# A change to a kernel

A Trainium2 kernel in raw Bass. Each change is traced through the code before it is run; then its result is given, and at the end why.

## The inputs

From the reference program:

~~~python
D_MODEL = 2048
BATCH = 1
SEQ = 256
DEPTH = 1
DEC_BATCH = 8
DEC_SEQ = 1
PAST_LEN = 2048
PAGE_SIZE = 128
F32 = jnp.float32
HEAD_DIM = 128
RET_HEADS = D_MODEL // (2 * HEAD_DIM)
NSA_HEADS = D_MODEL // (2 * HEAD_DIM)
NSA_KV_HEADS = 2
RET_W = RET_HEADS * HEAD_DIM
NSA_W = NSA_HEADS * HEAD_DIM
KV_W = NSA_KV_HEADS * HEAD_DIM
MIX_W = RET_W + NSA_W
RET_CHUNK = 128
RET_ROPE_THETA = 10000.0
ROPE_THETA = 500000.0
ROT_DIM = HEAD_DIM // 4
CMP_BLOCK = 64
SEL_TOPK = 16
WINDOW = 512
WIN_Q_BLOCK = 128
SEL_Q_BLOCK = 64
N_GROUPS = 4
EXPERTS_PER_GROUP = 8
N_EXPERTS = N_GROUPS * EXPERTS_PER_GROUP
EXPERT_TOPK = 2
D_EXPERT = 512
MOE_BLOCK = 128
LN_EPS = 1e-5
GN_EPS = 1e-5
NEG = -1e30
DEEPNORM_ALPHA = (2 * DEPTH) ** 0.25
DEEPNORM_BETA = (8 * DEPTH) ** -0.25
SPLITS = (RET_W, RET_W, RET_W, RET_W, NSA_W, KV_W, KV_W, KV_W, KV_W, KV_W, KV_W, NSA_HEADS * 3)
IN_W = sum(SPLITS)
kernel_name = 'retnet_nsa_hymba_hmoe_deepnorm_step'
~~~

The reference program's inputs, by name, type and shape:

~~~text
x_prompt: float32 [1, 256, 2048]
x_sample: float32 [8, 1, 2048]
cache_cmp_k: float32 [1, 160, 128, 2, 128]
cache_cmp_v: float32 [1, 160, 128, 2, 128]
cache_sel_k: float32 [1, 160, 128, 2, 128]
cache_sel_v: float32 [1, 160, 128, 2, 128]
cache_win_k: float32 [1, 8, 512, 2, 128]
cache_win_v: float32 [1, 8, 512, 2, 128]
state_ret: float32 [1, 8, 8, 128, 128]
page_table: int32 [8, 16]
w_in: float32 [1, 2048, 6680]
w_cmp_k: float32 [1, 64, 128]
w_cmp_v: float32 [1, 64, 128]
ret_gn_g: float32 [1, 1024]
w_o: float32 [1, 2048, 2048]
ln1_g: float32 [1, 2048]
ln1_b: float32 [1, 2048]
w_group: float32 [1, 2048, 4]
b_group: float32 [1, 4]
w_expert: float32 [1, 2048, 32]
b_expert: float32 [1, 32]
w_gate: float32 [1, 32, 2048, 512]
w_up: float32 [1, 32, 2048, 512]
w_down: float32 [1, 32, 512, 2048]
ln2_g: float32 [1, 2048]
ln2_b: float32 [1, 2048]
~~~

## The kernel

This version passes the check below. Parts that the changes do not touch are left out, as marked.

~~~python
from contextlib import ExitStack
import numpy as np
import concourse.bass as bass
from concourse import mybir
F32 = mybir.dt.float32
I32 = mybir.dt.int32
ALU = mybir.AluOpType
F32R = mybir.dt.float32r
ACT = mybir.ActivationFunctionType
AX_X = mybir.AxisListType.X
P = 128
D = 2048
KT = D // P
NP_TOK, NS_TOK = 256, 8
T = NP_TOK + NS_TOK
TOK = ((0, 128), (128, 128), (256, 8))
DH = 128
H = 8
KV = 2
# ... lines 20 to 24 left out
CHUNK = 512
# ... lines 26 to 30 left out
NG, EPG, NE, DE = 4, 8, 32, 512
BS = 64
NOVER = 2 * T // BS
NB = NE + NOVER
FAR = 65536.0
SCALE = DH ** -0.5
ALPHA = 2.0 ** 0.25
# ... lines 38 to 44 left out
def _layout(parts):
    at, places = 0, {}
# ... lines 47 to 53 left out
def constants():
# ... lines 55 to 61 left out
    (cr, sr), (cn, sn) = _rope_table(places, DH, 10000.0), _rope_table(places, DH // 4, 500000.0)
    twice = lambda t: np.concatenate([t.T, t.T], 0)
    crossed = np.concatenate([sr.T, -sr.T], 0)
    half = np.arange(16)
# ... lines 66 to 80 left out
    last = slot == BS - 1
# ... lines 82 to 98 left out
    row = np.arange(64)
# ... lines 100 to 114 left out
class Counter:
    def __init__(self, eng, sem):
        self.eng, self.sem, self.base, self.k, self.i, self.per = eng, sem, 0, 0, None, 0
    def enter(self, i, per):
        self.base, self.k, self.i, self.per = self.base + self.k, 0, i, per
    def leave(self, turns):
        assert self.k == self.per, (self.k, self.per)
        self.base, self.k, self.i = self.base + self.per * turns, 0, None
    def value(self):
        return self.base + self.k if self.i is None else self.i * self.per + (self.base + self.k)
    def link(self, ins):
        ins.then_inc(self.sem, 1)
        self.k += 1
        self.eng.wait_ge(self.sem, self.value())
class Memory:
    pass
def view(base, first, *dims):
    v = base[:, first:first + int(np.prod(dims))]
    if len(dims) == 1:
        return v
    names = "abcd"[:len(dims)]
    return v.rearrange(f"p ({' '.join(names)}) -> p {' '.join(names)}", **dict(zip(names, dims)))
class Taker:
    def __init__(self, base, first, end):
        self.base, self.at, self.end = base, first, end
    def __call__(self, *dims):
        v = view(self.base, self.at, *dims)
        self.at += int(np.prod(dims))
        assert self.at <= self.end, (self.at, self.end)
        return v
RING, PROJ = 0, 20480
WORK = PROJ + 2 * IN_W
KVC = WORK + 7168
CONST = KVC + 1024
MISC = CONST + 3200
XT0 = 47816
END = XT0 + KT * T
KEEP = 850
SLOT = 4 * CHUNK
# ... lines 154 to 160 stand in the diff
    c + 2 * DH * r for r in range(4) for c in (RQ, RK, RV, RG))
N_TILES = 2 * len(GROUP_COLS)
Q_TILE, R_TILE = 12, 20
FRONT_SLOTS = 6
G_Q, G_RQ, G_RK, G_KV5, G_KVW, G_RV, G_RG = range(7)
N_WIN = 6
def phase_f(nc, a, o, m, sem):
    arena, ps, ft, cst = m.arena, m.ps, m.xt, m.cst
    _, CP = constants()[0]
    c_ = lambda n, r=P: cst[0:r, CP[n][0]:CP[n][0] + CP[n][1]]
    ident = c_("ident")
    take = Taker(arena, 0, KVC)
    ring = take(FRONT_SLOTS, KT, DH)
    x = take(KT, T)
    gath, wsl = take(16, KV * DH), take(16, DH)
    wrep = take(2, DH)
    w_gl, gl_sb = take(KT, 32), take(T)
    tok = take(6, 2, KV * DH)
    cw = take(2, 2, KV * DH)
    kt, ck_t, v_t = take(2, KV, T), take(KV, T), take(2, NP_TOK)
# ... lines 181 to 184 left out
    mx, nm, sm, rc = (take(2, 2, 3) for _ in range(4))
# ... lines 186 to 193 left out
    stats, agg, rstd = take(2, 2, 6), take(2, 2, 2), take(2, 2)
    gn_t = take(H)
    page_of, half_of, gather_row, eighth = (take(n).bitcast(I32) for n in (2, 8, 8, NS_TOK))
    s_t, rows = m.s_t, m.rows
# ... lines 198 to 203 left out
    S = {n: sem(n) for n in names.split()}
# ... lines 205 to 214 left out
    with nc.Block() as block:
        @block.sync
        def _(sp):
            for part in (0, 1):
                sp.dma_start(x[:, 8 * part:8 * part + 8, :],
                             a["x_t"].rearrange("p (k t) -> p k t", k=KT)[:, 8 * part:8 * part + 8, :]).then_inc(loaded[part], 16)
            for n in range(N_TILES):
                if n >= FRONT_SLOTS:
                    sp.wait_ge(S["tile_done"], n - FRONT_SLOTS + 1)
                col = GROUP_COLS[n // 2] + DH * (n % 2)
                sp.dma_start(ring[:, n % FRONT_SLOTS], w_in[:, :, col:col + DH]).then_inc(w_full[n % FRONT_SLOTS], 16)
            sp.wait_ge(S["gath_free"], 17)
            sp.wait_ge(S["wsl_free"], 9)
# ... lines 228 to 230 left out
        def _(pool):
            pool.memset(zero, 0.0).then_inc(S["zero_ready"], 1)
            pool.memset(w_gl, 0.0).then_inc(S["zero_ready"], 1)
            for g in (0, 1):
                src = a["page_table"][4 * g:4 * g + 4, :].rearrange("s n -> (s n)").unsqueeze(1).unsqueeze(2)
                pool.dma_start(page_of[:, g:g + 1], src.broadcast_to([64, 2, 1])).then_inc(S["rows_in"], 16)
# ... lines 237 to 243 left out
            for kind in (0, 1):
                for quarter in range(4):
                    pool.wait_ge(S["wsl_free"], 4 * kind + quarter + 1)
                    pool.dma_start(wsl, a[("w_cmp_k", "w_cmp_v")[kind]][quarter * 16:quarter * 16 + 16, :]
                                   .unsqueeze(0).broadcast_to([P, 16, DH])).then_inc(S["wsl_in"], 16)
# ... lines 249 to 264 left out
        def _(act):
# ... lines 266 to 268 left out
            act.dma_start(w_gl[:, :, 0:NGL], a["w_gl"].rearrange("p (k n) -> p k n", k=KT)).then_inc(S["gl_in"], 16)
# ... lines 270 to 277 left out
            def tok_out(p):
                act.wait_ge(S["k_tok"], p + 1)
                A.copy(tok[:, p], ps[:, 2 + p % 2, :].rearrange("p (t c) -> p t c", t=2)).then_inc(S["tok_in"], 1)
# ... lines 281 to 284 left out
            def take_tile(n):
                act.wait_ge(S["tile_done"], n + 1)
                bank = ps[:, n % 2, 0:T]
                if n < 4:
                    A.copy(kt[:, n // 2, n % 2], bank).then_inc(S["a_free"], 1)
                elif n < 6:
                    A.copy(ck_t[:, n % 2], bank).then_inc(S["a_free"], 1)
                elif n < Q_TILE:
# ... lines 293 to 295 left out
                    A.copy(v_t[:, n % 2], bank[:, 0:NP_TOK]).then_inc(S["a_free"], 1)
                elif n < R_TILE:
# ... lines 298 to 300 left out
                    A.copy(q_t[:, i % 3], bank).then_inc(S["a_free"], 1)
                else:
                    r, j = (n - R_TILE) // 8, (n - R_TILE) % 8
                    h = 2 * r + j % 2
                    if j in (4, 5):
# ... lines 306 to 308 left out
                        A.copy(rv_t[:, j % 2], bank[:, 0:NP_TOK]).then_inc(S["a_free"], 1)
                    elif j in (6, 7):
# ... lines 311 to 313 left out
                        A.activation(rg_t[:, j % 2], bank[:, 0:NP_TOK], ACT.Silu).then_inc(S["a_free"], 1)
# ... lines 315 to 323 left out
            def retained(h):
# ... lines 325 to 327 left out
                A.activation(k_dec[:, u], ps[:, 2 + u, 256:512].rearrange("p (t d) -> p t d", t=2), ACT.Copy,
                             scale=c_("k_dec")[:, h:h + 1]).then_inc(S["r_kv"], 1)
            for n in range(N_TILES + 3):
# ... lines 331 to 336 left out
                if n == 10:
                    act.wait_ge(S["c4_ready"], 1)
                    A.copy(kc4, ps[:, 4, 0:8].rearrange("p (k b) -> p k b", k=KV))
                    A.copy(vc4[0:4, :], ps[0:4, 4, 256:512]).then_inc(S["c4_in"], 1)
                if n == 12:
                    act.wait_ge(S["gl_done"], 1)
                    A.copy(gl_sb, ps[:, 4, 0:T]).then_inc(S["gl_ev"], 1)
                if n == 13:
                    act.wait_ge(S["gl_fold"], 1)
                    A.activation(gates, ps[:, 5, 0:64].rearrange("p (t c) -> p t c", t=2)[:, :, 0:NGL], ACT.Sigmoid)
                    A.activation(gate_s[0:NS_TOK], ps[0:NS_TOK, 5, 64:64 + NGL], ACT.Sigmoid).then_inc(S["gates_in"], 1)
                    act.wait_ge(S["gates_in"], 1)
                    act.dma_start(m.ps_g, gate_s[0:NS_TOK]).then_inc(S["gate_out"], 16)
# ... lines 350 to 353 left out
                if Q_TILE + 3 <= n < R_TILE + 3:
                    act.wait_ge(S["n_pt"], n - Q_TILE - 2)
                    A.copy(prob_t[:, 0:512], ps[:, 4, :]).then_inc(S["a_pt"], 1)
# ... lines 357 to 362 left out
                if Q_TILE + 3 <= n < R_TILE + 3:
                    i = n - Q_TILE - 3
                    act.wait_ge(S["n_o"], i + 1)
                    A.copy(ft[:, H + i, 0:NP_TOK], ps[:, 7, 0:NP_TOK]).then_inc(S["n_out"], 1)
                if n >= R_TILE + 6:
                    r, j = (n - R_TILE) // 8, (n - R_TILE) % 8
                    if j in (6, 7):
                        h = 2 * r + j - 6
                        act.wait_ge(S["r_var"], h + 1)
                        A.activation(rstd[:, h % 2], agg[:, h % 2, :, 1], ACT.Sqrt, bias=c_("eps")).then_inc(S["r_std"], 1)
            act.wait_ge(S["s_rows"], 1)
            A.copy(rows[0:64, 0:3, :], ps[0:64, 2, 0:384].rearrange("p (g d) -> p g d", g=3))
            A.copy(rows[0:32, 3, :], ps[0:32, 2, 384:512]).then_inc(S["s_rows_in"], 1)
            act.wait_ge(S["s_rows_in"], 1)
            act.dma_start(m.ps_v.rearrange("s (h d) -> (s h) d", d=DH), rows[0:64, 0, :]).then_inc(S["s_kept"], 16)
            act.dma_start(m.kv5_d.rearrange("s x d -> (s x) d"), rows[0:64, 2, :]).then_inc(S["s_kept"], 16)
            act.dma_start(m.kvw_d.rearrange("s x d -> (s x) d"), rows[0:32, 3, :]).then_inc(S["s_kept"], 16)
# ... lines 380 to 388 left out
        def _(v):
# ... lines 390 to 398 left out
            def rope_full(n):
# ... lines 400 to 404 left out
                bank = ps[:, n % 2, 0:T]
# ... lines 406 to 408 left out
                v.sem_inc(S["v_free"], 1)
                v.tensor_tensor(by_head(G_RK if is_k else G_RQ)[:, h], r_tmp[0][:, NP_TOK:T], r_tmp[1][:, NP_TOK:T], ALU.add)
                done.link(v.tensor_tensor(out[:, 0:NP_TOK], r_tmp[0][:, 0:NP_TOK], r_tmp[1][:, 0:NP_TOK], ALU.add))
                v.sem_inc(S["r_k" if is_k else "r_q"], 1)
# ... lines 413 to 425 left out
            def shares(i):
# ... lines 427 to 438 left out
                v.sem_inc(S["n_prob"], 1)
            def masked(h):
                v.wait_ge(S["r_tr"], h + 1)
                v.tensor_tensor(att[:, h % 2], ps[:, 4 + h % 2, 0:256].rearrange("p (c i) -> p c i", c=2),
                                c_("dmask")[:, h * P:(h + 1) * P].unsqueeze(1).broadcast_to([P, 2, P]), ALU.mult).then_inc(S["r_attd"], 1)
# ... lines 444 to 448 left out
            def normed(h):
                u = h % 2
                v.wait_ge(S["r_o"], h + 1)
                bank = ps[:, 4 + u]
# ... lines 453 to 457 left out
                v.bn_aggr(agg[:, u, 1], stats[:, u, 1]).then_inc(S["r_var"], 1)
# ... lines 459 to 461 left out
                v.tensor_scalar(o_n[:, u, 1], o1[:, u], agg[:, u, 1, 0:1], rstd[:, u, 1:2], ALU.subtract, ALU.mult).then_inc(S["r_on"], 1)
# ... lines 463 to 540 left out
        def _(pe):
            def half(n, part):
# ... lines 543 to 559 left out
            def to_rows(n, src):
# ... lines 561 to 563 left out
                for t in (0, 1):
                    at = t * 256 + kv * P
# ... lines 566 to 738 left out
def phase_s(nc, a, o, m, sem):
    arena, ps, xt, ident, tr = m.arena, m.ps, m.xt, m.cst[:, 0:P], m.s_t
    (_, CP), (_, CS), _ = constants()
# ... lines 742 to 757 left out
    stats, agg, std = w(6), w(2), w(1)
# ... lines 759 to 773 left out
    S = {n: sem(n) for n in names.split()}
# ... lines 775 to 777 left out
    with nc.Block() as block:
        @block.sync
        def _(sp):
# ... lines 781 to 807 left out
        def _(pool):
# ... lines 809 to 820 left out
        def _(act):
# ... lines 822 to 831 left out
            def exps(h):
                act.wait_ge(S["s_nm"], h + 1)
                A.activation(prob[:, h, :], prob[:, h, :], ACT.Exp, bias=nm[:, h, 0:1], accum_out=sums[:, h, 0:1])
                A.activation(probw[:, h, :], probw[:, h, :], ACT.Exp, bias=nm[:, h, 1:2], accum_out=sums[:, h, 1:2]).then_inc(S["s_exp"], 1)
            def turned_probs(h):
                act.wait_ge(S["s_pt"], h + 1)
                A.copy(pt[:, h], ps[:, h, :].rearrange("p (j r) -> p j r", j=4)).then_inc(S["s_pt_a"], 1)
            def keep_out(q):
                act.wait_ge(S["s_vst"], 2 * q + 2)
                A.copy(outs[:, 2 * q:2 * q + 2, :], ps[:, 4 + q, :].rearrange("p (b d) -> p b d", b=2)).then_inc(S["s_out_a"], 1)
            for i in range(2 * NS_TOK):
                if i >= 2:
                    act.wait_ge(S["s_scored"], i - 1)
                for c in range(5):
                    n = 5 * i + c
                    act.wait_ge(S["s_turned"], n + 1)
                    A.copy(keys_t[:, i % 2, c], ps[:, 5 + n % 3, :]).then_inc(S["s_keys"], 1)
                if i == 2:
                    act.wait_ge(S["s_cmax"], 1)
                    A.activation(prob_c[0:64, :], prob_c[0:64, :], ACT.Exp, bias=cn[0:64], accum_out=csum[0:64]).then_inc(S["s_cexp"], 1)
# ... lines 852 to 858 left out
            A.activation(std[0:64, :], agg[0:64, 1:2], ACT.Sqrt, bias=m.cst[0:64, CP["eps"][0]:CP["eps"][0] + 1]).then_inc(S["s_std"], 1)
            turned_probs(1)
            act.wait_ge(S["s_ft"], 1)
            A.copy(xt[:, 0:H, NP_TOK:T], ps[:, 2, 256:320].rearrange("p (s h) -> p h s", h=H)).then_inc(S["s_ftin"], 1)
            keep_out(2)
            act.wait_ge(S["s_ot"], 1)
            A.copy(xt[:, H:2 * H, NP_TOK:T], ps[:, 0, 0:64].rearrange("p (s h) -> p h s", h=H)).then_inc(S["s_fin"], 1)
# ... lines 866 to 868 left out
        def _(v):
# ... lines 870 to 975 left out
            v.bn_aggr(agg[0:64, :], stats[0:64, :]).then_inc(S["s_var"], 1)
# ... lines 977 to 985 left out
        def _(pe):
            id64 = ident[0:64, 0:64]
            def turns(i):
                b, kv = i // 2, i % 2
                for c in range(5):
# ... lines 991 to 997 left out
                    for j in range(4):
                        rows = pages[b % 4][:, 4 * c + j, :] if c < 4 else windows[:, b % N_WIN, j * KV * DH:(j + 1) * KV * DH]
# ... lines 1000 to 1018 left out
            def turn_peaks(h):
# ... lines 1020 to 1022 left out
                pe.transpose(ps[0:2, 3, 0:P], mx[:, h, :], ident).then_inc(S["s_mxt"], 1)
            def turn_back(h):
# ... lines 1025 to 1027 left out
                pe.transpose(ps[:, 3, 404:406], m_row[0:2, :], ident[0:2, 0:2]).then_inc(S["s_back"], 1)
# ... lines 1029 to 1041 left out
            def values(b):
                h, u, i = b // 4, b % 4, NS_TOK + b
                cols = slice((b % 2) * 256, (b % 2) * 256 + 256)
                if b == 0:
                    pe.wait_ge(S["s_keys"], 10 * NS_TOK)
# ... lines 1047 to 1059 left out
            def fold(q):
                pe.wait_ge(S["s_out_v" if q % 2 else "s_out_a"], q // 2 + 1)
                for b in (2 * q, 2 * q + 1):
                    for kv in range(KV):
                        at = 8 * b + 4 * kv
# ... lines 1065 to 1071 left out
            for i in range(2 * NS_TOK + 1):
                if i < 2 * NS_TOK:
                    turns(i)
                if i == 1:
# ... lines 1076 to 1081 left out
                    for h in (0, 1):
                        for br, new in ((0, [sk[:, 4 + kv, 4 * h:4 * h + 4] for kv in range(KV)]), (1, [wk[:, kv, 4 * h:4 * h + 4] for kv in range(KV)])):
                            at = 256 + 8 * h + 4 * br
# ... lines 1085 to 1113 left out
            pe.transpose(ps[0:64, 2, 0:DH], ot_r, ident).then_inc(S["s_or"], 1)
# ... lines 1115 to 1121 left out
            fold(0)
            values(5)
            fold(1)
            values(6)
            values(7)
            fold(2)
            fold(3).then_inc(S["s_ot"], 1)
def phase_m(nc, a, o, m, sem):
    arena, ps, xt = m.arena, m.ps, m.xt
    _, _, (cr, CR) = constants()
    r_ = lambda n, r=P: m.cr[0:r, CR[n][0]:CR[n][0] + CR[n][1]]
# ... lines 1133 to 1158 stand in the diff
    slot_of = [big(3, P), big(3, P)]
    rows_of = [big(3, 2 * NB), big(3, 2 * NB)]
    big = Taker(arena, XT0, END)
    xs = big(KT, BS)
    hb = big(DE)
    hs = big(DE // P, BS)
# ... lines 1165 to 1172 stand in the diff
    fills = [0] * NSLOT
    w_o = a["w_o"].rearrange("(k p) n -> p k n", p=P)
    wg = a["w_gate"].rearrange("e (p k) f -> e p k f", p=P)
    wu = a["w_up"].rearrange("e (p k) f -> e p k f", p=P)
    wd = a["w_down"].rearrange("e (k p) f -> e p k f", p=P)
    y_halves = m.y_d.rearrange("t (a c) -> (t a) c", a=2)
    n_wo = 16
    spare = [s for s in range(NSLOT) if s not in ((n_wo + 12 * NE) % NSLOT, (n_wo + 12 * NE + 1) % NSLOT)]
    def chunk_slot(e, j):
        c = n_wo + 12 * e + j
# ... lines 1183 to 1189 left out
    ln2 = [ring[:, s] for s in ln2_slot]
    y_at = [[ring[:, spare[12 - 6 + 3 * k + t]] for t in range(3)] for k in (0, 1)]
    with nc.Block() as block:
        def extra(eng):
            eng.wait_ge(S["c_idx"], 2)
            return eng.value_load(m.over[0:1, NOVER:NOVER + 1], min_val=0, max_val=NOVER)
        @block.sync
        def _(sp):
            def weights(e, eid, j):
                s, _ = chunk_slot(e, j)
                if j < 8:
                    src = (wg, wu)[j % 2][eid, :, 4 * (j // 2):4 * (j // 2) + 4, :]
                    sp.dma_start(ring[:, s].rearrange("p (k f) -> p k f", k=4), src).then_inc(full[s], 16)
# ... lines 1203 to 1211 stand in the diff
                    if c >= NSLOT:
                        sp.wait_ge(S["used"], c - NSLOT + 1)
                    weights(e, e, j)
            for k, name in enumerate(("ln2_g", "ln2_b")):
                sp.wait_ge(S["used"], n_wo + 12 * NE + k - NSLOT + 1)
                sp.dma_start(ln2[k], a[name].broadcast_to([P, D])).then_inc(S["f_ln"], 16)
            n_over = extra(sp)
            for i in range(NOVER):
                with sp.If(n_over > i):
                    eid = sp.value_load(m.over[0:1, i:i + 1], min_val=0, max_val=NE - 1)
                    sp.wait_ge(S["used"], n_wo + 12 * (NE + i))
                    for j in range(12):
                        weights(NE + i, eid, j)
            sp.wait_ge(S["d_ys"], n_over * 16 + 16 * NE)
            for t, (t0, n) in enumerate(TOK):
                for k in (0, 1):
                    sp.dma_start(y_at[k][t][0:n, :], m.y_d[k * T + t0:k * T + t0 + n, :]).then_inc(S[f"f_y{t}"], 16)
            sp.wait_ge(S["f_st"], 48)
        @block.gpsimd
        def _(pool):
# ... lines 1232 to 1236 left out
            def scatter(e, index):
                pool.wait_ge(S["d_ye"], e + 1)
                pool.indirect_dma_start(
                    out=y_halves, out_offset=bass.IndirectOffsetOnAxis(ap=index, axis=0), in_=ye, in_offset=None,
                    bounds_check=4 * T + 1, oob_is_err=False).then_inc(S["d_ys"], 16)
            pool.wait_ge(S["c_idx"], 1)
            pool.wait_ge(S["c_hst"], 48)
            gather(0, m.src[0:BS, 0:1])
            gather(1, m.src[0:BS, 1:2])
            for e in range(NE):
                if e + 2 < NE:
                    pool.wait_ge(S["d_xt"], e + 1)
                    gather(e + 2, m.src[0:BS, e + 2:e + 3])
                scatter(e, m.dst[:, e:e + 1])
            n_over = extra(pool)
            for i in range(NOVER):
                with pool.If(n_over > i):
                    pool.wait_ge(S["d_xt"], NE + i)
                    gather(NE + i, m.src[0:BS, NE + i:NE + i + 1])
                    scatter(NE + i, m.dst[:, NE + i:NE + i + 1])
# ... lines 1257 to 1279 stand in the diff
            A.activation(sel, sel, ACT.Exp).then_inc(S["c_exp"], 1)
            act.wait_ge(S["c_idx"], 1)
            def expert(e):
                act.wait_ge(S["used"], n_wo + 12 * e + 8)
                A.activation(hb[BS:P, :], ps[0:BS, 0, :], ACT.Silu).then_inc(S["d_sil"], 1)
                act.wait_ge(S["d_ht"], e + 1)
                A.copy(hs, ps[:, 1, 0:4 * BS].rearrange("p (k s) -> p k s", s=BS)).then_inc(S["d_hs"], 1)
                act.wait_ge(S["used"], n_wo + 12 * e + 12)
                if e:
                    act.wait_ge(S["d_ys"], 16 * e)
                bank = 4 + 2 * (e % 2)
# ... lines 1291 to 1296 stand in the diff
                with act.If(n_over > i):
                    expert(NE + i)
            for t, (_, n) in enumerate(TOK):
                act.wait_ge(S["f_mv"], t + 1)
                A.activation(rstd[0:n, t:t + 1], agg[0:n, t, 1:2], ACT.Sqrt, bias=r_("eps", n)).then_inc(S["f_std"], 1)
            for t, (t0, n) in enumerate(TOK):
                act.wait_ge(S["f_o"], t + 1)
                dst = o["y_s"].rearrange("a b d -> (a b) d") if t == 2 else o["y_p"][0, t0:t0 + n, :]
                act.dma_start(dst, h[0:n, t, :]).then_inc(S["f_st"], 16)
# ... lines 1306 to 1340 stand in the diff
            def first_max(out, vals, top, desc, n):
                done.link(v.tensor_reduce(top, vals, AX_X, ALU.max))
                done.link(v.tensor_tensor(out, vals, b3(top, n), ALU.is_equal))
                done.link(v.tensor_tensor(out, out, desc.unsqueeze(1).broadcast_to([P, 3, n]), ALU.mult))
                done.link(v.tensor_reduce(tm, out, AX_X, ALU.max))
                done.link(v.tensor_tensor(out, out, b3(tm, n), ALU.is_equal))
            first_max(goh, gl, gm, r_("desc4"), NG)
            v.tensor_tensor(pg, gl, b3(gm, NG), ALU.subtract).then_inc(S["c_gx"], 1)
            e4 = lg[:, :, NG:].rearrange("p t (g e) -> p t g e", g=NG)
            for t in range(3):
                last = v.tensor_tensor(el[:, t], e4[:, t], goh[:, t].unsqueeze(2).broadcast_to([P, NG, EPG]), ALU.mult)
# ... lines 1352 to 1356 left out
            v.tensor_tensor(sel, sel, b3(em, EPG), ALU.subtract).then_inc(S["c_sub"], 1)
            v.wait_ge(S["c_exp"], 2)
# ... lines 1359 to 1375 left out
            v.tensor_tensor(sums[:, 1], sums[:, 0], both[:, 2], ALU.add).then_inc(S["c_e"], 1)
# ... lines 1377 to 1385 left out
            v.wait_ge(S["c_cum"], 1)
# ... lines 1387 to 1390 left out
            v.tensor_copy(nb_w[0:NE, :], nb_t[0:NE, :].broadcast_to([NE, P])).then_inc(S["c_nb"], 1)
# ... lines 1392 to 1402 left out
            v.wait_ge(S["c_bs"], 1)
# ... lines 1404 to 1417 left out
            last.then_inc(S["c_rows"], 1)
            v.wait_ge(S["c_tab"], 1)
            rows = ps[:, 7, 0:NB]
            v.tensor_scalar(dst_f, rows, 2.0, r_("half2"), ALU.mult, ALU.add)
            done.link(v.tensor_scalar(none_f, rows, 0.0, r_("none_dst"), ALU.is_equal, ALU.mult))
            done.link(v.tensor_tensor(dst_f, dst_f, none_f, ALU.add))
            v.tensor_copy(m.dst, dst_f)
            done.link(v.tensor_scalar(none_f, rows, 0.0, r_("none_src"), ALU.is_equal, ALU.mult))
            done.link(v.scalar_tensor_tensor(none_f, rows, -1.0, none_f, ALU.add, ALU.add))
            done.link(v.tensor_scalar(src_f, rows, T + 0.5, -float(T), ALU.is_gt, ALU.mult))
            done.link(v.tensor_tensor(src_f, src_f, none_f, ALU.add))
            v.tensor_copy(m.gate, ps[:, 7, NB:2 * NB])
            v.tensor_copy(m.src, src_f).then_inc(S["c_idx"], 1)
            done.link(v.tensor_tensor(endb, base, nb_rep, ALU.add))
            done.link(v.tensor_tensor(ge[0:1], endb[0:1].unsqueeze(1).broadcast_to([1, NOVER, NE]),
                                      r_("over", 1).unsqueeze(2).broadcast_to([1, NOVER, NE]), ALU.is_le))
            done.link(v.tensor_reduce(over_f[0:1, 0:NOVER], ge[0:1], AX_X, ALU.add))
            done.link(v.tensor_scalar(over_f[0:1, 0:NOVER], over_f[0:1, 0:NOVER], float(NE - 1), None, ALU.min))
            done.link(v.tensor_copy(over_f[0:1, NOVER:NOVER + 1], endb[0:1, NE - 1:NE]))
# ... lines 1437 to 1451 stand in the diff
            n_over = extra(v)
            for i in range(NOVER):
                with v.If(n_over > i):
                    turned(NE + i)
                    expert(NE + i)
            v.wait_ge(S["f_ln"], 32)
            for t, (_, n) in enumerate(TOK):
                v.wait_ge(S[f"f_y{t}"], 32)
                for k in (0, 1):
                    done.link(v.tensor_tensor(h[0:n, t], h[0:n, t], y_at[k][t][0:n, :], ALU.add))
# ... lines 1462 to 1468 stand in the diff
                done.link(v.scalar_tensor_tensor(h[0:n, t], h[0:n, t], agg[0:n, t, 0:1], ln2[0][0:n, :], ALU.subtract, ALU.mult))
# ... lines 1470 to 1502 stand in the diff
                pe.matmul(ps[:, 5, 32 * t:32 * t + 32], r_("before"), both[:, t], start=True, stop=(t == 0))
                if t:
                    pe.matmul(ps[:, 5, 32 * t:32 * t + 32], r_("ones"), both[:, 0] if t == 1 else sums[:, 0], start=False, stop=True)
            pe.matmul(ps[0:NE, 6, 0:1], sums[:, 1], r_("ones")[:, 0:1], start=True, stop=True)
            pe.matmul(ps[:, 6, 32:64], r_("ones"), sums[:, 1], start=True, stop=True).then_inc(S["c_cum"], 1)
            pe.wait_ge(S["c_nb"], 1)
            pe.matmul(ps[:, 6, 64:96], nb_w[0:NE, :], r_("lt32", NE), start=True, stop=True).then_inc(S["c_bs"], 1)
            pe.wait_ge(S["c_rows"], 1)
            for k in (0, 1):
                for t in range(3):
                    last = pe.matmul(ps[:, 7, 0:2 * NB], slot_of[k][:, t], rows_of[k][:, t],
                                     start=(k == 0 and t == 0), stop=(k == 1 and t == 2))
            last.then_inc(S["c_tab"], 1)
            id64 = ident[0:BS, 0:BS]
            def turn_tokens(e):
                pe.wait_ge(d_xg[e % 2], 16 * (e // 2 + 1))
                rows = xg[0:BS, e % 2].rearrange("s (p k) -> s k p", k=KT)
                for k in range(KT):
                    last = pe.transpose(ps[:, 2 + k // 8, (k % 8) * BS:(k % 8 + 1) * BS], rows[:, k, :], id64)
                last.then_inc(S["d_xt"], 1)
            def expert(e, ahead):
                pe.wait_ge(S["d_xs"], e + 1)
                if e:
                    pe.wait_ge(S["d_hb"], e)
                for i in range(4):
                    slots = []
                    for j in (2 * i, 2 * i + 1):
                        s, filled = chunk_slot(e, j)
                        pe.wait_ge(full[s], filled)
# ... lines 1532 to 1536 left out
                    for u in (0, 1):
                        last[u].then_inc(S["used"], 1)
                if ahead:
                    turn_tokens(e + 1)
                pe.wait_ge(S["d_hb"], e + 1)
                for f in range(4):
                    last = pe.transpose(ps[:, 1, f * BS:(f + 1) * BS], hb[BS:P, f * P:(f + 1) * P], ident[BS:P, BS:P])
                last.then_inc(S["d_ht"], 1)
                pe.wait_ge(S["d_hs"], e + 1)
                if e >= 2:
                    pe.wait_ge(S["d_ye"], e - 1)
                for f in range(4):
                    s, filled = chunk_slot(e, 8 + f)
                    pe.wait_ge(full[s], filled)
# ... lines 1551 to 1553 left out
                    last.then_inc(S["used"], 1)
# ... lines 1555 to 1562 left out
def trunk(nc, a, o, upto=9):
    with ExitStack() as ctx:
        m = Memory()
        keep_t = ctx.enter_context(nc.sbuf_tensor("keep", [P, KEEP], F32))
        m.arena = ctx.enter_context(nc.sbuf_tensor("arena", [P, END], F32))
        m.ps = ctx.enter_context(nc.psum_tensor("ps", [P, 8, 512], F32))
        def sem(name):
            return ctx.enter_context(nc.semaphore(name))
        def dram(name, shape, dt=F32):
            return nc.dram_tensor(name, shape, dt).ap()
        m.xt = view(m.arena, XT0, KT, T)
# ... lines 1574 to 1576 left out
        m.s_t, m.rows = m.small(7, 64), m.small(4, DH)
# ... lines 1578 to 1589 left out
        m.cr = keep(constants()[2][0].shape[1])
# ... lines 1591 to 1608 left out
def host_layout(i):
    f = np.ascontiguousarray
    i = {k: np.asarray(v) for k, v in i.items()}
    (cp, _), (cs, _), (cr, _) = constants()
# ... lines 1613 to 1616 left out
    half = np.tile(4 * (p % 2) + q, (1, 2)).astype(np.int32)
# ... lines 1618 to 1628 left out
        "w_r": tiles(np.concatenate([i["w_group"][0], i["w_expert"][0]], 1)),
# ... lines 1630 to 1643 left out
~~~

## The check

Each version is built for the chip and then run in the instruction-level simulator with its race detector on. The run must end, and the outputs must be finite and agree with the reference within bounds. A version can fail by a data race, a semaphore race, a deadlock, NaN or inf, wrong values, a read of memory that it has not written, or a refusal by the build. The simulator fills memory that was never written with NaN and refuses most reads of bytes that still belong to an earlier tile.

## Change 1, to the kernel above

~~~diff
--- before.py
+++ after.py
@@ -154,7 +154,7 @@
 NSLOT = 17
 H0 = NSLOT * SLOT
 LN0 = H0 + 3 * D
-WR0 = LN0 + 2 * D
+WR0 = LN0 + KT * T
 TMP0 = WR0 + KT * (NG + NE)
 KV_COLS = (SK, WK, CK, CV, SV, WV)
 GROUP_COLS = KV_COLS + tuple(NQ + 2 * DH * r for r in range(4)) + tuple(
@@ -1133,26 +1133,31 @@
     ident = r_("ident")
     ring = view(arena, 0, NSLOT, SLOT)
     h = view(arena, H0, 3, D)
-    ln = view(arena, LN0, 2, D)
+    ht = view(arena, LN0, KT, T)
     xg = view(arena, LN0, 2, D)
     w_r = view(arena, WR0, KT, NG + NE)
-    ht = xt
-    sm = Taker(arena, TMP0, XT0)
-    smp = sm(KT, 32)
-    stats, agg, rstd = sm(3, 4, 6), sm(3, 2), sm(3)
-    bias, lg = sm(NG + NE), sm(3, NG + NE)
+    n_lg = NG + NE
+    lasting = Taker(arena, XT0 - 44, XT0)
+    agg, rstd, shift, gb_x = lasting(3, 2), lasting(3), lasting(3), lasting(2, KT)
+    ln1 = view(arena, WR0, 2, D // 2)
+    sm = Taker(arena, TMP0, XT0 - 44)
+    stats = sm(3, KT, 6)
+    gb_r, cols = sm(2, KT), sm(2)
+    spread, lg_t = sm(2, n_lg), sm(T)
+    ge = sm(NOVER, NE)
+    gb_in, diag = view(ge.rearrange("p a b -> p (a b)"), 0, P), view(ge.rearrange("p a b -> p (a b)"), P, 2, n_lg)
+    bias, lg = sm(n_lg), sm(3, n_lg)
     gm, gs, tm, goh, pg = sm(3), sm(3), sm(3), sm(3, NG), sm(3, NG)
     el, sel = sm(3, NG, EPG), sm(3, EPG)
     em, es, m1, m2 = sm(3), sm(3), sm(3), sm(3)
     oh = [sm(3, EPG), sm(3, EPG)]
     e12 = [sm(3, NG, EPG), sm(3, NG, EPG)]
     both, sums = sm(3, NE), sm(2, NE)
-    nb_t, nb_w, base, endb = sm(1), sm(P), sm(NE), sm(NE)
+    nb_t, nb_w, base, endb = sm(1), lg_t[:, 0:P], sm(NE), sm(NE)
     nb_rep = sm(NE)
     prod = sm(3, NE)
     rank, turn, eid, ovb, more, blk = (sm(2, 3) for _ in range(6))
     gate_w = sm(2, 3)
-    ge = sm(NOVER, NE)
     over_f = sm(NOVER + 1)
     dst_f, src_f, none_f = sm(NB), sm(NB), sm(NB)
     big = Taker(arena, XT0, END)
@@ -1165,8 +1170,8 @@
     ye = big(D // 2)
     cur = big(2).bitcast(I32)
     names = (
-        "c_in c_x c_smp c_acc c_mv c_std c_h c_hst c_ht c_hti c_lg c_gx c_sub c_exp c_e c_cum c_nb c_bs c_rows c_tab c_idx "
-        "used d_xt d_xs d_sil d_hb d_ht d_hs d_ye d_ys d_seen f_ln f_y0 f_y1 f_y2 f_mv f_std f_o f_st ")
+        "c_in c_x0 c_x1 c_x2 c_x3 c_gbt c_gb c_bcol c_gw c_cols c_diag c_spread c_hp c_tr c_rows_in c_lt c_lt_in c_mv c_std c_h c_hst c_lg c_gx c_sub c_exp c_e c_cum c_nb c_bs c_rows c_tab c_idx "
+        "used d_xt d_xs d_sil d_hb d_ht d_hs d_ye d_ys d_seen d_xm d_ln d_ln_free f_ln f_y0 f_y1 f_y2 f_mv f_std f_o f_st ")
     S = {n: sem(n) for n in names.split()}
     full = [sem(f"full{j}") for j in range(NSLOT)]
     d_xg = [sem("d_xg0"), sem("d_xg1")]
@@ -1203,9 +1208,7 @@
                 else:
                     sp.dma_start(ring[:, s], wd[eid, :, j - 8, :]).then_inc(full[s], 16)
             for c in range(n_wo):
-                n4, q = c // 4, c % 4
-                sp.dma_start(ring[:, c].rearrange("p (k n) -> p k n", k=4),
-                             w_o[:, 4 * q:4 * q + 4, n4 * CHUNK:(n4 + 1) * CHUNK]).then_inc(full[c], 16)
+                sp.dma_start(ring[:, c].rearrange("p (k n) -> p k n", k=KT), w_o[:, :, c * P:(c + 1) * P]).then_inc(full[c], 16)
             for e in range(NE):
                 for j in range(12):
                     c = n_wo + 12 * e + j
@@ -1257,23 +1260,30 @@
         @block.scalar
         def _(act):
             A = nc.scalar
+            for part in range(4):
+                act.dma_start(ht[:, 4 * part:4 * part + 4, :],
+                              a["x_t"].rearrange("p (k t) -> p k t", k=KT)[:, 4 * part:4 * part + 4, :]).then_inc(S[f"c_x{part}"], 16)
+                if part == 0:
+                    act.dma_start(m.cr, a["const_r"]).then_inc(S["c_in"], 16)
+                    act.dma_start(w_r, a["w_r"].rearrange("p (k n) -> p k n", k=KT)).then_inc(S["c_in"], 16)
+                    for j, name in enumerate(("ln1_g", "ln1_b")):
+                        act.dma_start(gb_in[KT * j:KT * j + KT, :], a[name].rearrange("a (k p) -> (a k) p", p=P)).then_inc(S["c_in"], 16)
+                        act.dma_start(gb_x[:, j, :], a[name].rearrange("a (p k) -> p (a k)", p=P)).then_inc(S["c_in"], 16)
+                    act.dma_start(bias, a["b_r"].broadcast_to([P, n_lg])).then_inc(S["c_in"], 16)
+            for n in range(KT):
+                act.wait_ge(S["c_tr"], n + 1)
+                cols_n = slice(n * P, (n + 1) * P)
+                A.copy(h[:, 0:2, cols_n], ps[:, 2 + n % 2, 0:2 * P].rearrange("p (t c) -> p t c", t=2))
+                A.copy(h[0:NS_TOK, 2, cols_n], ps[0:NS_TOK, 2 + n % 2, 2 * P:3 * P]).then_inc(S["c_rows_in"], 1)
+            act.wait_ge(S["c_lt"], 1)
+            A.copy(lg_t[0:n_lg, :], ps[0:n_lg, 4, 0:T]).then_inc(S["c_lt_in"], 1)
+            act.wait_ge(S["c_mv"], 1)
+            A.activation(rstd, agg[:, :, 1], ACT.Sqrt, bias=r_("eps")).then_inc(S["c_std"], 1)
+            act.wait_ge(S["c_h"], 1)
             for t, (t0, n) in enumerate(TOK):
-                act.dma_start(h[0:n, t, :], a["x"][t0:t0 + n, :]).then_inc(S["c_x"], 16)
-            act.dma_start(m.cr, a["const_r"]).then_inc(S["c_in"], 16)
-            act.dma_start(w_r, a["w_r"].rearrange("p (k n) -> p k n", k=KT)).then_inc(S["c_in"], 16)
-            act.dma_start(bias, a["b_r"].broadcast_to([P, NG + NE])).then_inc(S["c_in"], 16)
-            act.dma_start(ln[:, 0, :], a["ln1_g"].broadcast_to([P, D])).then_inc(S["c_in"], 16)
-            act.dma_start(ln[:, 1, :], a["ln1_b"].broadcast_to([P, D])).then_inc(S["c_in"], 16)
-            act.wait_ge(S["c_in"], 80)
-            for t, (_, n) in enumerate(TOK):
-                act.wait_ge(S["c_mv"], t + 1)
-                A.activation(rstd[0:n, t:t + 1], agg[0:n, t, 1:2], ACT.Sqrt, bias=r_("eps", n)).then_inc(S["c_std"], 1)
-            for t, (t0, n) in enumerate(TOK):
-                act.wait_ge(S["c_h"], t + 1)
+                A.activation(h[0:n, t], h[0:n, t], ACT.Identity, bias=shift[0:n, t:t + 1], scale=rstd[0:n, t:t + 1]).then_inc(S["c_h"], 1)
+                act.wait_ge(S["c_h"], t + 2)
                 act.dma_start(m.h_d[t0:t0 + n, :], h[0:n, t, :]).then_inc(S["c_hst"], 16)
-            for k in range(KT):
-                act.wait_ge(S["c_ht"], k + 1)
-                A.copy(ht[:, k, :], ps[:, k % 2, 0:T]).then_inc(S["c_hti"], 1)
             act.wait_ge(S["c_gx"], 1)
             A.activation(pg, pg, ACT.Exp).then_inc(S["c_exp"], 1)
             act.wait_ge(S["c_sub"], 1)
@@ -1291,6 +1301,10 @@
                 A.activation(ye.rearrange("p (a c) -> p a c", a=2), ps[:, bank:bank + 2, :], ACT.Copy,
                              scale=m.gate[:, e:e + 1]).then_inc(S["d_ye"], 1)
             for e in range(NE):
+                if e in (1, 3):
+                    act.wait_ge(S["d_ln_free"], e // 2 + 1)
+                    for j, name in enumerate(("ln1_g", "ln1_b")):
+                        act.dma_start(ln1[:, j, :], a[name][:, e // 2 * D // 2:(e // 2 + 1) * D // 2].broadcast_to([P, D // 2])).then_inc(S["d_ln"], 16)
                 expert(e)
             n_over = extra(act)
             for i in range(NOVER):
@@ -1306,35 +1320,49 @@
         @block.vector
         def _(v):
             done = m.dve
-            done.link(v.memset(smp, 0.0))
-            v.tensor_copy(smp[:, :, 0:NS_TOK], xt[:, :, NP_TOK:T]).then_inc(S["c_smp"], 1)
-            v.wait_ge(S["c_x"], 48)
-            for n4 in range(4):
-                v.wait_ge(S["used"], 4 * (n4 + 1))
-                cols = slice(n4 * CHUNK, (n4 + 1) * CHUNK)
-                row, bank = h[0:NS_TOK, 2, cols], 3 * (n4 % 2) + 2
-                done.link(v.scalar_tensor_tensor(row, row, ALPHA, ps[0:NS_TOK, bank, :], ALU.mult, ALU.add))
-                for t in (0, 1):
-                    v.scalar_tensor_tensor(h[:, t, cols], h[:, t, cols], ALPHA, ps[:, 3 * (n4 % 2) + t, :], ALU.mult, ALU.add)
-                for j in (1, 2):
-                    done.link(v.tensor_tensor(row, ps[32 * j:32 * j + NS_TOK, bank, :], row, ALU.add))
-                v.tensor_tensor(row, ps[96:96 + NS_TOK, bank, :], row, ALU.add).then_inc(S["c_acc"], 1)
-                v.wait_ge(S["c_acc"], n4 + 1)
-                for t, (_, n) in enumerate(TOK):
-                    last = v.bn_stats(stats[0:n, t, n4, :], h[0:n, t, cols])
-            done.link(last)
-            v.wait_ge(S["c_in"], 80)
+            done.link(v.memset(agg, 1.0))
+            v.wait_ge(S["c_in"], 112)
+            v.wait_ge(S["c_gbt"], 1)
+            done.link(v.tensor_copy(gb_r.rearrange("p j k -> p (j k)"), ps[:, 5, 0:2 * KT]))
+            v.sem_inc(S["c_gb"], 1)
+            v.wait_ge(S["c_bcol"], 1)
+            v.tensor_tensor(w_r, w_r, gb_r[:, 0].unsqueeze(2).broadcast_to([P, KT, n_lg]), ALU.mult).then_inc(S["c_gw"], 1)
+            v.wait_ge(S["c_cols"], 1)
+            done.link(v.tensor_copy(cols[0:n_lg, :], ps[0:n_lg, 5, 64:66]))
+            for j in (0, 1):
+                last = v.tensor_scalar(diag[0:n_lg, j], ident[0:n_lg, 0:n_lg], cols[0:n_lg, j:j + 1], None, ALU.mult)
+            last.then_inc(S["c_diag"], 1)
+            v.wait_ge(S["c_spread"], 1)
+            v.tensor_copy(spread[:, 0], ps[:, 5, 128:128 + n_lg])
+            v.tensor_tensor(spread[:, 1], ps[:, 5, 128 + n_lg:128 + 2 * n_lg], bias, ALU.add)
+            def row_stats(n):
+                v.wait_ge(S["c_rows_in"], n + 1)
+                for t, (_, rows) in enumerate(TOK):
+                    last = v.bn_stats(stats[0:rows, t, n, :], h[0:rows, t, n * P:(n + 1) * P])
+                return last
+            for n in range(KT):
+                if n % 4 == 0:
+                    v.wait_ge(S[f"c_x{n // 4}"], 16)
+                v.wait_ge(S["used"], n + 1)
+                v.scalar_tensor_tensor(ht[:, n, :], ht[:, n, :], ALPHA, ps[:, n % 2, 0:T], ALU.mult, ALU.add).then_inc(S["c_hp"], 1)
+                if n >= 2:
+                    row_stats(n - 2)
+            row_stats(KT - 2)
+            done.link(row_stats(KT - 1))
             for t, (_, n) in enumerate(TOK):
-                v.bn_aggr(agg[0:n, t, :], stats[0:n, t].rearrange("p a b -> p (a b)")).then_inc(S["c_mv"], 1)
-            for t, (_, n) in enumerate(TOK):
-                v.wait_ge(S["c_std"], t + 1)
-                done.link(v.reciprocal(rstd[0:n, t:t + 1], rstd[0:n, t:t + 1]))
-                done.link(v.scalar_tensor_tensor(h[0:n, t], h[0:n, t], agg[0:n, t, 0:1], ln[0:n, 0], ALU.subtract, ALU.mult))
-                v.scalar_tensor_tensor(h[0:n, t], h[0:n, t], rstd[0:n, t:t + 1], ln[0:n, 1], ALU.mult, ALU.add).then_inc(S["c_h"], 1)
+                last = v.bn_aggr(agg[0:n, t, :], stats[0:n, t].rearrange("p a b -> p (a b)"))
+            last.then_inc(S["c_mv"], 1)
             done.link(v.memset(lg, 0.0))
+            v.wait_ge(S["c_std"], 1)
+            done.link(v.reciprocal(rstd, rstd))
+            done.link(v.tensor_scalar(shift, agg[:, :, 0], -1.0, None, ALU.mult))
             v.wait_ge(S["c_lg"], 1)
             for t, (_, n) in enumerate(TOK):
-                last = v.tensor_tensor(lg[0:n, t], ps[0:n, 2 + t, 0:NG + NE], bias[0:n, :], ALU.add)
+                last = v.scalar_tensor_tensor(lg[0:n, t], spread[0:n, 0], shift[0:n, t:t + 1], ps[0:n, 5, t * n_lg:(t + 1) * n_lg], ALU.mult, ALU.add)
+            done.link(last)
+            v.tensor_tensor(shift, shift, rstd, ALU.mult).then_inc(S["c_h"], 1)
+            for t, (_, n) in enumerate(TOK):
+                last = v.scalar_tensor_tensor(lg[0:n, t], lg[0:n, t], rstd[0:n, t:t + 1], spread[0:n, 1], ALU.mult, ALU.add)
             done.link(last)
             gl = lg[:, :, 0:NG]
             b3 = lambda t, n: t.unsqueeze(2).broadcast_to([P, 3, n])
@@ -1437,15 +1465,27 @@
             v.tensor_copy(m.over[0:1, :], over_f[0:1, :]).then_inc(S["c_idx"], 1)
             def turned(e):
                 v.wait_ge(S["d_xt"], e + 1)
-                v.tensor_copy(xs.rearrange("p (a k) s -> p a (k s)", a=2), ps[:, 2:4, :]).then_inc(S["d_xs"], 1)
+                per_row = lambda j: gb_x[:, j].unsqueeze(2).broadcast_to([P, KT, BS])
+                turned_rows = ps[:, 2:4, :].rearrange("p a (k s) -> p (a k) s", s=BS)
+                v.tensor_tensor(xs, turned_rows, per_row(0), ALU.mult).then_inc(S["d_xm"], 1)
+                v.wait_ge(S["d_xm"], e + 1)
+                v.tensor_tensor(xs, xs, per_row(1), ALU.add).then_inc(S["d_xs"], 1)
             def expert(e):
                 v.wait_ge(S["d_sil"], e + 1)
                 v.tensor_tensor(hb[BS:P, :], hb[BS:P, :], ps[BS:P, 0, :], ALU.mult).then_inc(S["d_hb"], 1)
+            def residual(part):
+                half = slice(part * D // 2, (part + 1) * D // 2)
+                v.wait_ge(S["d_ln"], 32 * (part + 1))
+                v.wait_ge(S["c_hst"], 48)
+                for t, (_, n) in enumerate(TOK):
+                    done.link(v.scalar_tensor_tensor(h[0:n, t, half], h[0:n, t, half], ALPHA, ln1[0:n, 0], ALU.mult, ALU.mult))
+                    last = v.scalar_tensor_tensor(h[0:n, t, half], ln1[0:n, 1], ALPHA, h[0:n, t, half], ALU.mult, ALU.add)
+                last.then_inc(S["d_ln_free"], 1)
             turned(0)
-            v.wait_ge(S["c_hst"], 48)
-            for t, (_, n) in enumerate(TOK):
-                v.tensor_scalar(h[0:n, t], h[0:n, t], ALPHA, None, ALU.mult)
+            v.sem_inc(S["d_ln_free"], 1)
             for e in range(NE):
+                if e in (2, 4):
+                    residual(e // 2 - 1)
                 expert(e)
                 if e + 1 < NE:
                     turned(e + 1)
@@ -1462,7 +1502,7 @@
                 for c in range(4):
                     last = v.bn_stats(stats[0:n, t, c, :], h[0:n, t, c * CHUNK:(c + 1) * CHUNK])
                 done.link(last)
-                v.bn_aggr(agg[0:n, t, :], stats[0:n, t].rearrange("p a b -> p (a b)")).then_inc(S["f_mv"], 1)
+                v.bn_aggr(agg[0:n, t, :], stats[0:n, t, 0:4].rearrange("p a b -> p (a b)")).then_inc(S["f_mv"], 1)
             for t, (_, n) in enumerate(TOK):
                 v.wait_ge(S["f_std"], t + 1)
                 done.link(v.reciprocal(rstd[0:n, t:t + 1], rstd[0:n, t:t + 1]))
@@ -1470,33 +1510,46 @@
                 v.scalar_tensor_tensor(h[0:n, t], h[0:n, t], rstd[0:n, t:t + 1], ln2[1][0:n, :], ALU.mult, ALU.add).then_inc(S["f_o"], 1)
         @block.tensor
         def _(pe):
-            pe.wait_ge(S["c_smp"], 1)
-            for n4 in range(4):
-                if n4 >= 2:
-                    pe.wait_ge(S["c_acc"], n4 - 1)
-                for q in range(4):
-                    c = 4 * n4 + q
-                    pe.wait_ge(full[c], 16)
-                    for kk in range(4):
-                        for t, (t0, n) in enumerate(TOK[0:2]):
-                            pe.matmul(ps[0:n, 3 * (n4 % 2) + t, :], xt[:, 4 * q + kk, t0:t0 + n], ring[:, c, kk * CHUNK:(kk + 1) * CHUNK],
-                                      start=(q == 0 and kk == 0), stop=(q == 3 and kk == 3))
-                    for kk in range(4):
-                        last = pe.matmul(ps[32 * kk:32 * kk + 32, 3 * (n4 % 2) + 2, :], smp[:, 4 * q + kk, :], ring[:, c, kk * CHUNK:(kk + 1) * CHUNK],
-                                         start=(q == 0), stop=(q == 3))
-                    last.then_inc(S["used"], 1)
-            pe.wait_ge(S["c_in"], 80)
-            pe.wait_ge(S["c_h"], 3)
-            for k in range(KT):
-                if k >= 2:
-                    pe.wait_ge(S["c_hti"], k - 1)
-                for t, (t0, n) in enumerate(TOK):
-                    last = pe.transpose(ps[:, k % 2, t0:t0 + n], h[0:n, t, k * P:(k + 1) * P], ident[0:n, 0:n])
-                last.then_inc(S["c_ht"], 1)
-            pe.wait_ge(S["c_hti"], KT)
+            def spread_affine():
+                pe.wait_ge(S["c_in"], 112)
+                pe.transpose(ps[:, 5, 0:2 * KT], gb_in[0:2 * KT, :], ident[0:2 * KT, 0:2 * KT]).then_inc(S["c_gbt"], 1)
+                pe.wait_ge(S["c_gb"], 1)
+                for k in range(KT):
+                    last = pe.matmul(ps[0:n_lg, 5, 65:66], w_r[:, k, :], gb_r[:, 1, k:k + 1], start=(k == 0), stop=(k == KT - 1))
+                last.then_inc(S["c_bcol"], 1)
+                pe.wait_ge(S["c_gw"], 1)
+                for k in range(KT):
+                    last = pe.matmul(ps[0:n_lg, 5, 64:65], w_r[:, k, :], r_("ones")[:, 0:1], start=(k == 0), stop=(k == KT - 1))
+                last.then_inc(S["c_cols"], 1)
+                pe.wait_ge(S["c_diag"], 1)
+                for j in (0, 1):
+                    last = pe.matmul(ps[:, 5, 128 + j * n_lg:128 + (j + 1) * n_lg], r_("ones", n_lg), diag[0:n_lg, j], start=True, stop=True)
+                last.then_inc(S["c_spread"], 1)
+            def from_tile(n):
+                pe.wait_ge(S["c_hp"], n + 1)
+                if n >= 2:
+                    pe.wait_ge(S["c_rows_in"], n - 1)
+                for t, (t0, rows) in enumerate(TOK):
+                    last = pe.transpose(ps[0:rows, 2 + n % 2, t * P:(t + 1) * P], ht[:, n, t0:t0 + rows], ident)
+                last.then_inc(S["c_tr"], 1)
+                last = pe.matmul(ps[0:n_lg, 4, 0:T], w_r[:, n, :], ht[:, n, :], start=(n == 0), stop=(n == KT - 1))
+                if n == KT - 1:
+                    last.then_inc(S["c_lt"], 1)
+            for n in range(KT):
+                pe.wait_ge(full[n], 16)
+                if n >= 2:
+                    pe.wait_ge(S["c_hp"], n - 1)
+                for k in range(KT):
+                    last = pe.matmul(ps[:, n % 2, 0:T], ring[:, n, k * P:(k + 1) * P], xt[:, k, :], start=(k == 0), stop=(k == KT - 1))
+                    if k == 7 and n >= 1:
+                        if n == 1:
+                            spread_affine()
+                        from_tile(n - 1)
+                last.then_inc(S["used"], 1)
+            from_tile(KT - 1)
+            pe.wait_ge(S["c_lt_in"], 1)
             for t, (t0, n) in enumerate(TOK):
-                for k in range(KT):
-                    last = pe.matmul(ps[0:n, 2 + t, 0:NG + NE], ht[:, k, t0:t0 + n], w_r[:, k, :], start=(k == 0), stop=(k == KT - 1))
+                last = pe.matmul(ps[0:n, 5, t * n_lg:(t + 1) * n_lg], lg_t[0:n_lg, t0:t0 + n], ident[0:n_lg, 0:n_lg], start=True, stop=True)
             last.then_inc(S["c_lg"], 1)
             pe.wait_ge(S["c_e"], 1)
             for t in range(3):
~~~

### Trace

1. The hunks, in order.
   - `WR0 = LN0 + KT * T` moves `w_r` and TMP0 up.
   - Views: `ht` moves to LN0, `lasting` holds 44 floats, `ln1` overlays `w_r` and part of the scratch, `nb_w` lies in `lg_t`, and `gb_in` and `diag` lie in `ge`.
   - Semaphores: new `c_*`, `d_xm`, `d_ln`, `d_ln_free`.
   - sync: `w_o` arrives as 16 column tiles.
   - scalar: loads `x_t`, turns tiles back into `h` rows, applies Identity normalisation, loads `ln1` in halves at e=1 and e=3.
   - vector: affine folding, `ht` residual add, statistics, logits, `turned` in two operations, `residual`.
   - tensor: out-projection in banks 0/1, transposes in 2/3, logits in 4, small products in 5.

2. Space. H0=34816, LN0=40960, WR0=45184, TMP0=45760, XT0=47816. `lasting`: 6+3+3+32=44, exact. `sm` has 47772-45760=2012 floats. The takes: stats 288, gb_r and cols 34 (322), spread 72 and lg_t 264 (658), ge 256 (914), bias and lg 144 (1058), gm to pg 33 (1091), el and sel 120 (1211), em to m2 12 (1223), oh 48, e12 192 (1463), both and sums 160 (1623), nb_t/base/endb 65 (1688), nb_rep 32, prod 96 (1816), rank to gate_w 42 (1858), over_f 9, dst/src/none 120 (1987). This fits. `gb_in` and `diag` need 128+72=200 of 256.

3. Projection. Tile n fills slot n with 16x128 = 2048 floats. `ring[:, n, k*P:(k+1)*P]` against `xt[:, k, :]` gives 128 features by 264 tokens, which fits a bank. The feature is n*128+p, the layout `x_t` has when viewed with `k=KT`. `used` still gets 16 increments, each on the k=15 matmul, the last reader of the slot. Sync's first reuse, c=17, waits for used 1, which frees slot 0.

4. Could the three-way handoff deadlock?
   - n=0: PE needs full[0] and gives used 1.
   - n=1: after k=7, `spread_affine` needs c_in 112. The DMAs are const_r, w_r, four affine loads and bias: 7*16=112. Vector begins with the same affine chain, so c_gbt, c_gb, c_bcol, c_gw, c_cols, c_diag and c_spread alternate without a cycle. Vector then takes tile 0 (used 1 already given), and c_hp 1 releases `from_tile(0)`.
   - n=7: PE needs c_hp 6 to reuse bank 1; `from_tile(6)` needs c_hp 7 and c_rows_in 5. Vector at n=6 gives c_hp 7 before `row_stats(4)`, which needs c_rows_in 5, supplied after `from_tile(4)` in PE trip 5.
   - End: `from_tile(15)` needs c_hp 16 and c_rows_in 14; `row_stats(14)` needs c_rows_in 15, from trip 15. No cycle.

5. Do the interleaved groups clear one another? The Trainium skill's PSUM page says a `first_mm` clears the whole bank on the written quadrants. The paused projection is in bank 0 or 1, the transposes in 2 or 3, the long logits group alone in 4. In bank 5 the column 65 group finishes before column 64 starts, the two spread groups are one matmul each, and the three final ones also. A clear drops bits, not data, so columns 65 and 128 onward survive.

6. Bank collisions. Vector's `gb_r` copy is linked before `sem_inc(c_gb)`. Its read of columns 64:66 comes before c_diag. Its reads of 128:200 precede c_hp 1, which PE needs next; the later writes to bank 5 follow. Scalar reads bank 2+n%2, and tile n+2 waits c_rows_in n+1. Bank 4 is read after c_lt and c_lt_in is waited. Bank 0/1 reuse waits c_hp n-1. All closed.

7. Arithmetic of the logits. `gb_r` holds features k*128+p, matching the `ht` tiles. c_bcol is taken from unscaled `w_r`, and vector scales only after it. Column 64 is the sum of g*w, column 65 b@W. `ones` against `diag` spreads each to all partitions. The logit is rstd*(raw - mean*colsum) + (b@W + bias), the required value. `shift` is -mean at the first use, `done.link(last)` follows, and only then is it multiplied by rstd.

8. Unwritten rows. `rstd` and `shift` cover 128 partitions, but tile 2 has statistics on 8 only. `memset(agg, 1.0)` is linked first, so the square root and reciprocal are finite there. `stats` holds 16 equal groups of 128 columns; the final norm narrows to `0:4`. `lg` is zeroed and linked.

9. `c_h` has increments from two engines. Scalar waits 1, which only vector can supply; each Identity then adds 1 and the waits are for 2, 3, 4. No other increment can stand in. `h` is normalised after c_mv, so after vector's statistics; scalar's own copies were seen through c_rows_in by vector before c_mv. `h_d` is stored with c_hst, 48 in all.

10. Expert input. `gb_x` gives partition p features p*16+k, and `xg` is viewed `s (p k) -> s k p`, the same order. Merging a (step 512) with k (step 64, count 8) is a uniform step. The first operation reads one PSUM tensor, legal for VectorE. `d_xm` waits e+1 before the in-place add, and the DVE page's warning about unguarded read-after-write is met. Is `xs` overwritten while PE reads it? `turned(e+1)` follows `d_sil` e+1, which follows used 16+12e+8, so the readers are done. Overflow trips keep the count, since the conditions are a prefix.

11. `xg` lies over `ht` (4096 of 4224 floats). The gathers wait c_idx, after c_lg and so after all PE reads of `ht`. Any row a gather skips holds finite data, from `ht` or from an earlier gather.

12. `ln1` covers 45184 to 47232, scratch offsets below 1472: stats through the first floats of `both`. Which accesses are still pending at e=1? `nb_w`, `both` and `w_r` were read by PE before c_bs/c_tab, which vector waited on. `ge` was reduced under a link. `over_f`, `src_f` and the `lasting` values lie above 1472. `d_ln_free` 1 is raised after `turned(0)`, whose d_xm wait follows all of these. Closed.

13. Halves. e=1 loads columns 0:1024, e=3 loads 1024:2048 after `d_ln_free` 2. That increment is the last operation of `residual(0)`, run by vector at e=2 before `expert(2)`, so scalar at e=3 is not in a cycle. `residual(0)` waits d_ln 32 and only two DMAs can be counted then; `residual(1)` waits 64. Formula: h*ALPHA*g, linked, then b*ALPHA + h, the scaled residual. It waits c_hst 48 before changing `h`.

14. Scratch reuse elsewhere. `nb_w` writes `lg_t` after c_cum, later than PE's c_lg reads. `slot_of` at XT0 overwrites `xt` after used 16. The left-out lines could use a removed name such as `ln` or `smp`; that cannot be seen. The three phases' full semaphore total cannot be formed either; this phase holds 53+17+2=72.

15. Weighing. No fault was found. The riskiest new access is the `ln1` DMA over routing scratch at e=1, closed by `act.wait_ge(S["d_ln_free"], e // 2 + 1)` after `turned(0)`. The next is the paused accumulation in bank 0/1, closed by separate banks. The remaining risk is in unseen lines. The forecast is a pass.

Verdict before the run: it passes the check (chance of passing: 86 in 100).

### Result

The version passed the check.

## Why change 1 passed

A near version failed with a semaphore race:

~~~text
SemaphoreRace: DVE (I-6491) waits for semaphore $113 c_x >= 32, which can be met by Activation (I-6045) (incremented it to 32) and also by Activation (I-6047) (incremented it to 64): on hardware the wait may pass after either.
~~~

From that version to this one (the hunks that bear on the fault; 2 others are left out):

~~~diff
--- before.py
+++ after.py
@@ -1171,6 +1171,6 @@
     cur = big(2).bitcast(I32)
     names = (
-        "c_in c_x c_gbt c_gb c_bcol c_gw c_cols c_diag c_spread c_hp c_tr c_rows_in c_lt c_lt_in c_mv c_std c_h c_hst c_lg c_gx c_sub c_exp c_e c_cum c_nb c_bs c_rows c_tab c_idx "
-        "used d_xt d_xs d_sil d_hb d_ht d_hs d_ye d_ys d_seen d_ln d_ln_free f_ln f_y0 f_y1 f_y2 f_mv f_std f_o f_st ")
+        "c_in c_x0 c_x1 c_x2 c_x3 c_gbt c_gb c_bcol c_gw c_cols c_diag c_spread c_hp c_tr c_rows_in c_lt c_lt_in c_mv c_std c_h c_hst c_lg c_gx c_sub c_exp c_e c_cum c_nb c_bs c_rows c_tab c_idx "
+        "used d_xt d_xs d_sil d_hb d_ht d_hs d_ye d_ys d_seen d_xm d_ln d_ln_free f_ln f_y0 f_y1 f_y2 f_mv f_std f_o f_st ")
     S = {n: sem(n) for n in names.split()}
     full = [sem(f"full{j}") for j in range(NSLOT)]
@@ -1263,5 +1263,5 @@
             for part in range(4):
                 act.dma_start(ht[:, 4 * part:4 * part + 4, :],
-                              a["x_t"].rearrange("p (k t) -> p k t", k=KT)[:, 4 * part:4 * part + 4, :]).then_inc(S["c_x"], 16)
+                              a["x_t"].rearrange("p (k t) -> p k t", k=KT)[:, 4 * part:4 * part + 4, :]).then_inc(S[f"c_x{part}"], 16)
                 if part == 0:
                     act.dma_start(m.cr, a["const_r"]).then_inc(S["c_in"], 16)
@@ -1343,5 +1343,5 @@
             for n in range(KT):
                 if n % 4 == 0:
-                    v.wait_ge(S["c_x"], 16 * (n // 4 + 1))
+                    v.wait_ge(S[f"c_x{n // 4}"], 16)
                 v.wait_ge(S["used"], n + 1)
                 v.scalar_tensor_tensor(ht[:, n, :], ht[:, n, :], ALPHA, ps[:, n % 2, 0:T], ALU.mult, ALU.add).then_inc(S["c_hp"], 1)
~~~

The easiest place to break was the load of `x_t` in four DMAs, all issued by scalar with no wait between them, while vector takes the parts one at a time. The code gives each part its own semaphore, `.then_inc(S[f"c_x{part}"], 16)`, and vector waits `v.wait_ge(S[f"c_x{n // 4}"], 16)` at n = 0, 4, 8 and 12. Each wait can be met by one DMA only, and 16 is that DMA's whole count.

The near version put all four on `c_x` and waited for 16, 32, 48 and 64. The message shows DVE's wait for 32 open to two Activation increments, the one to 32 and the one to 64. Four loads of 16 make 64, so they are likely the second and the fourth load. The deciding rule is in the message and in the Trainium skill's DMA page: DMAs finish on up to 16 engines independently, so a shared count can be filled by a later DMA while an earlier one is still landing. `ht[:, 4:8]` could then be stale at n = 4; that was not run on a chip.

Shared counts remain legal where the wait takes the full total: `c_in` at 112 for seven DMAs, and `d_ln` at 32, where the next pair waits for `d_ln_free` 2.

The trace in hindsight. The forecast was right. The recounts agree: 1987 floats of scratch in 2012, `c_in` 7*16=112, `c_hp` and `c_rows_in` in trips 7 and 15, and 53+17+2=72 semaphores. Steps 4 to 6 and 9 to 13 carried the verdict. The real near risk was passed over: step 1 folds the four `c_x` semaphores into "new `c_*`", and no later step tests the waits at n = 0, 4, 8, 12 against the four unordered DMAs. Step 13 did apply that kind of test to `d_ln`. Step 14 left removed names and the full semaphore total open because lines are left out; the pass settles both for the build and the simulator.

To carry over. Where a load is split into several DMAs in flight and the consumer takes the parts one by one, check that each partial wait has its own semaphore, or that each increment a wait on a shared one does not count is ordered after that wait or after the increments it counts.
